# A change to a kernel

A Trainium2 kernel in raw Bass. Each change is traced through the code before it is run; then its result is given, and at the end why.

## The inputs

From the reference program:

~~~python
D_MODEL = 1024
BATCH = 1
SEQ = 512
DEPTH = 1
GRID_W = 64
CTX_LEN = 256
RET_HEADS = 4
RET_DK = 128
RET_DV = 128
RET_CHUNK = 128
GLA_HEADS = 4
GLA_DK = 64
GLA_DV = 128
GLA_RANK = 16
GLA_TAU = 16.0
GLA_CHUNK = 64
RET_WIDTH = RET_HEADS * RET_DV
GLA_WIDTH = GLA_HEADS * GLA_DV
D_MIX = RET_WIDTH + GLA_WIDTH
D_FF = 2816
N_MOD = 9
ROPE_BASE = 10000.0
EPS = 1e-6
IN_WIDTHS = (RET_HEADS * RET_DK, RET_HEADS * RET_DK, RET_WIDTH, RET_WIDTH,
             GLA_HEADS * GLA_DK, GLA_HEADS * GLA_DK, GLA_WIDTH, GLA_WIDTH, GLA_RANK, GLA_RANK)
IN_COLS = sum(IN_WIDTHS)
IN_SPLITS = tuple(int(v) for v in np.cumsum(IN_WIDTHS)[:-1])
N_ATTN_HEADS = 8
HEAD_DIM = 64
ATTN_WIDTH = N_ATTN_HEADS * HEAD_DIM
N_RG_BLOCKS = 8
RG_WIDTH = 512
RG_BLOCK = RG_WIDTH // N_RG_BLOCKS
MIX_WIDTH = ATTN_WIDTH + RG_WIDTH
IN_COLS_2 = 3 * ATTN_WIDTH + 2 * RG_WIDTH
DILATED_PATTERNS = ((128, 1), (512, 4), (2048, 16))
BAND_BLOCK = 64
ROPE_THETA = 10000.0
CONV_WIDTH = 4
RG_C = 8.0
def setup_inputs(seed=0):
    out = dict(first_inputs(seed))
    for name, value in second_inputs(seed + 1).items():
        if name != "x":
            out[name + "_2"] = value
    return out
def setup_inputs(seed=0):
    import zlib
    import numpy as np
    out = dict(_drawn_inputs(seed))
    spreads = {}
    factors = {'norm1_w': 5.843,
     'ret_norm_w': 6.61,
     'gla_norm_w': 6.976,
     'norm3_w': 6.271,
     'rg_a_b_2': 8.0,
     'rg_x_b_2': 8.0,
     'norm_cross_g_2': 8.0,
     'norm_mem_g_2': 6.988,
     'norm_mlp_g_2': 5.491}
    for name, (base, spread) in spreads.items():
        noise = np.random.default_rng([zlib.crc32(name.encode()), seed]).standard_normal(out[name].shape)
        drawn = base * np.exp(spread * noise) if base else spread * noise
        out[name] = jnp.asarray(drawn.astype(out[name].dtype))
    for name, factor in factors.items():
        out[name] = (out[name] * factor).astype(out[name].dtype)
    return out
~~~

## The kernel

This version passes the check below. Parts that the changes do not touch are left out, as marked.

~~~python
import math
from contextlib import ExitStack
import numpy as np
import concourse.bass as bass
from concourse import mybir
P = 128
D = 1024
KC = D // P
LAT, CTX = 512, 256
TOK = LAT + CTX
HALF = TOK // 2
DFF = 2816
# ... lines 13 to 16 left out
NMOD = 9
EPS = 1e-6
RING = 4
PANEL = KC * P
# ... lines 21 to 50 left out
P_CO = P_CQ + 4
P_MLP = P_CO + 4
N_PANELS = P_MLP + 2 * DFF2 // P
# ... lines 54 to 65 stand in the diff
WIN_ALONE = 18
WIN_CONTEXT = 16
FILL = (18, 19, 20, 21)
# ... lines 69 to 74 left out
DH = 64
# ... lines 76 to 82 left out
TILES = TOK // P
LT = LAT // P
HEADS = 4
LR_COLS = 48
LR_ROWS = 112
UW = 896
LEVELS = (1, 2, 4, 8, 16, 32, 64)
MASKED = len(LEVELS)
TOP = MASKED + 2
# ... lines 92 to 99 stand in the diff
    with ExitStack() as stack:
        KB = 1024
        origin = -(-nc.sbuf_base // 64) * 64
        def at(name, cols, offset, dt=f32, rows=P):
            return nc.alloc_sbuf_tensor_at(name, [rows, cols], dt, offset=origin + offset)
        R_RAW, R_HI, R_LO, R_XL, R_XC, R_H, R_G = 0, 16 * KB, 32 * KB, 48 * KB, 64 * KB, 72 * KB, 120 * KB
        R_TMP, R_ADA, R_VEC = 168 * KB, 180 * KB, 202 * KB
# ... lines 107 to 124 left out
        up_b = at("up_b", TOK, R_TMP)
        p7s = at("p7s", HALF, R_TMP + 6 * KB)
        s3 = at("s3", 512, R_TMP + 3 * KB)
        act_a = at("act_a", 2 * TOK, R_TMP)
        prod = at("prod", 2 * TOK, R_TMP + 6 * KB)
        ada_at = (R_MORE, R_H + 6 * KB, R_H + 30 * KB, R_G + 33 * KB, R_H + 15 * KB, R_H + 39 * KB, R_G, R_G + 8 * KB)
        ada_f = [at(f"ada_f{k}", KC * ADA_COLS, ada_at[k]) for k in range(KC)]
# ... lines 132 to 142 stand in the diff
        eps_t, zero_t, row_sel = eps_zero[:, 0:1], eps_zero[:, 1:2], eps_zero[:, 2:4]
        head_rms = at("head_rms", 2 * LT, R_VEC + 2336)
        rms = at("rms", LT + TILES, R_VEC + 5952)
        v_sum = at("v_sum", TILES * HEADS, R_VEC + 4992)
# ... lines 147 to 153 stand in the diff
        gg = at("gg", HEADS * LAT, R_G + 28 * KB)
        gf = at("gf", 2 * TOK, R_G + 36 * KB)
        gb = at("gb", 2 * TOK, R_G + 42 * KB)
        rv = at("rv", LT * 512, R_ADA)
        gv = at("gv", LT * 512, R_ADA + 8 * KB)
        gq = at("gq", 2 * LAT, R_ADA + 16 * KB)
# ... lines 160 to 186 left out
        s_gla = at("s_gla", 2 * TILES * LAT, R_G)
        ctx_k = [at(f"ctx_k{hp}", 2 * CTX, R_G + (12 + 12 * hp) * KB) for hp in range(2)]
        q_lv = at("q_lv", 2 * LAT, R_ADA)
        k_lv = at("k_lv", 2 * LAT, R_ADA + 4 * KB)
        d_lv = at("d_lv", 4 * LAT, R_H + 32 * KB)
        cum = at("cum", 4 * LAT, R_H + 40 * KB)
# ... lines 193 to 199 stand in the diff
        aq = at("aq", 4 * LAT, R_G)
        ak = at("ak", 4 * LAT, R_G + 8 * KB)
        av = at("av", LT * 512, R_G + 16 * KB)
        ru = at("ru", 4 * LAT, R_G + 24 * KB)
        ry = at("ry", 4 * LAT, R_G + 32 * KB)
        ck = at("ck", HEADS * CTX, R_G + 40 * KB)
        cv = at("cv", 2 * 512, R_G + 44 * KB)
        cs_in = at("cs_in", 2 * LAT, R_ADA)
        pos_i = at("pos_i", LAT, R_ADA + 4 * KB, i32)
        angle = at("angle", LAT, R_ADA + 6 * KB)
        turns = at("turns", LAT, R_ADA + 8 * KB)
        cs2 = at("cs2", 2 * LAT, R_TMP + 8 * KB)
        mem_sq = at("mem_sq", KC * CTX, R_ADA + 10 * KB)
        mem_sum = at("mem_sum", CTX, R_ADA + 18 * KB)
# ... lines 214 to 220 stand in the diff
        prob_b = at("prob_b", P_BUFS // 2 * LAT, R_XC)
        stat = at("stat", 3 * P_BUFS, R_ADA + 16 * KB)
        inv_diag = at("inv_diag", P_BUFS * P, R_ADA + 17 * KB)
        prob_t = [[at("prob_t00", LT * LAT, R_H + 32 * KB), at("prob_t01", LT * LAT, R_ADA)],
                  [at("prob_t10", LT * LAT, R_G + 24 * KB), at("prob_t11", LT * LAT, R_G + 32 * KB)]]
        uc = at("uc", 4 * LAT, R_ADA)
        rg_sb = at("rg_sb", 16 * P, R_ADA + 8 * KB)
# ... lines 228 to 232 left out
        ps = stack.enter_context(nc.psum_tensor("ps", [P, 8 * 512], f32))
        def bank(b, n=512, c0=0):
            return ps[:, b * 512 + c0:b * 512 + c0 + n]
        sems = {}
        def sem(name):
            sems[name] = stack.enter_context(nc.semaphore(name))
            return sems[name]
        raw_ready = [sem(f"raw_ready{s}") for s in range(RING)]
        hi_done, lo_done, panel_done = sem("hi_done"), sem("lo_done"), sem("panel_done")
        ada_ready = [sem(f"ada_ready{s}") for s in range(ADA_RING)]
# ... lines 243 to 249 stand in the diff
        condt_loaded, condt_ready, ada_mods = sem("condt_loaded"), sem("condt_ready"), sem("ada_mods")
        act_chain, dve_chain = sem("act_chain"), sem("dve_chain")
        mods_ready = sem("mods_ready")
        silu_done, up_evac, ghi_done, g_ready, down_evac = (sem(n) for n in ("silu_done", "up_evac", "ghi_done", "g_ready", "down_evac"))
        sq_ready, sum_done, stats_ready, root_ready, diag_ready, rstd_ready, xn_ready, hhi_done, h_ready = (
            sem(n) for n in ("sq_ready", "sum_done", "stats_ready", "root_ready", "diag_ready", "rstd_ready", "xn_ready", "hhi_done",
                             "h_ready"))
        out_done = sem("out_done")
        small_loaded = sem("small_loaded")
        mem_loaded, pos_loaded, win2_evac, cs_arg, cs_ready, rope2_done, bias_loaded, rg_loaded, cq_evac = (
            sem(n) for n in ("mem_loaded", "pos_loaded", "win2_evac", "cs_arg", "cs_ready", "rope2_done", "bias_loaded", "rg_loaded", "cq_evac"))
        a_scores, a_max, a_exp, a_prob, a_trans, a_copied, a_values = (
            sem(n) for n in ("a_scores", "a_max", "a_exp", "a_prob", "a_trans", "a_copied", "a_values"))
        rg_conv, rg_gates, rg_sig, rg_la, rg_exp, rg_v, rg_root, rg_hid = (
            sem(n) for n in ("rg_conv", "rg_gates", "rg_sig", "rg_la", "rg_exp", "rg_v", "rg_root", "rg_hid"))
        ls_exp, lsig_ready = sem("ls_exp"), sem("lsig_ready")
        lr_lo_done = sem("lr_lo_done")
        lr_split, lr_pe, lr_act, gate_act, gate_dve = (sem(n) for n in ("lr_split", "lr_pe", "lr_act", "gate_act", "gate_dve"))
        win_evac, rope_loaded, rope_done, u_loaded, masks_loaded = (
            sem(n) for n in ("win_evac", "rope_loaded", "rope_done", "u_loaded", "masks_loaded"))
        decay_made, exp_ready, s_ready, s_evac, pv_done = (sem(n) for n in ("decay_made", "exp_ready", "s_ready", "s_evac", "pv_done"))
        o_ready, o_copied, osq_ready, var_ready, oroot_ready, o_scaled, ohi_done, mix_ready = (
            sem(n) for n in ("o_ready", "o_copied", "osq_ready", "var_ready", "oroot_ready",
                             "o_scaled", "ohi_done", "mix_ready"))
        means_ready, rows_ready = sem("means_ready"), sem("rows_ready")
        mem_squared, mem_summed, mem_stats, mem_root, mem_inverse, mem_hi, mem_ready = (
            sem(n) for n in ("mem_squared", "mem_summed", "mem_stats", "mem_root", "mem_inverse", "mem_hi", "mem_ready"))
        lat_rows, gelu_done = sem("lat_rows"), sem("gelu_done")
        cum_ready, hdiag_ready, spread_ready = sem("cum_ready"), sem("hdiag_ready"), sem("spread_ready")
        rv_copied = sem("rv_copied")
        pair_rows = sem("pair_rows")
        last_ready = sem("last_ready")
        keys_ready = sem("keys_ready")
        h32_done, t_sums, t_rounded, t_ready, t4_rounded, t4_ready = (
            sem(n) for n in ("h32_done", "t_sums", "t_rounded", "t_ready", "t4_rounded", "t4_ready"))
        s_made, s_hi, s_lo, prod_done, seeded, x_silu, b_made, p1_made, g1_rounded, out_half = (
            sem(n) for n in ("s_made", "s_hi", "s_lo", "prod_done", "seeded", "x_silu", "b_made", "p1_made", "g1_rounded", "out_half"))
        qk_copied, v_centred = sem("qk_copied"), sem("v_centred")
        d_ready, x_ready, qk_ready, unit_ready, unit_dve, unit_act, ctx_arg, ctx_exp = (
            sem(n) for n in ("d_ready", "x_ready", "qk_ready", "unit_ready", "unit_dve", "unit_act", "ctx_arg", "ctx_exp"))
# ... lines 290 to 300 left out
        def apart_means():
            return ps[:, :].rearrange("p (t n) -> p t n", n=2 * 512)[:, :, 512:513].rearrange("p t o -> p (t o)")
# ... lines 303 to 312 left out
        def vcol(name, j=0, n=1):
            return vec[:, VEC_AT[name] + j:VEC_AT[name] + j + n]
# ... lines 315 to 334 left out
        norms = [Norm(0, TOK, (sc(0), sc(1)), (md(0, 0), md(1, 0))),
                 Norm(1, TOK, (sc(2), sc(3)), (md(0, 3), md(1, 3))),
                 Norm(2, LAT, (sc(4),), (md(0, 6),)),
                 Norm(3, LAT, (vc("final_norm_w"),), None, True),
                 Norm(4, LAT, (sc(0),), None),
                 Norm(5, LAT, (vc("norm_cross_g_2"),), None),
# ... lines 341 to 343 left out
        def hidden_groups():
            f, rows = 0, []
            f = FF
            for layer, (p0, T, sizes, gated) in ((1, (P_FFN2, LAT, FF_GROUPS, True)), (2, (P_MLP, LAT, (8,) * 4, False))):
                p, o = p0, L1_OUTS + (KC, 6 * KC)[layer - 1]
                for n, g in enumerate(sizes):
                    n_up = (2 if gated else 1) * g
                    rows.append(dict(layer=layer, n=n, T=T, g=g, gated=gated, p_up=p, p_down=p + n_up, f0=f, o0=o, last=n == len(sizes) - 1))
                    p += n_up + KC
                    f += g
                    o += KC
# ... lines 355 to 360 stand in the diff
            return L1_OUTS + {1: 0, 2: 1, 3: 4, 4: 4, 5: 5, 6: 6, 7: 10}[n] * KC
        def pair_group(m):
# ... lines 363 to 395 left out
        SELF = attention_items(8, aq, ak, av, DH, LAT, 0, 0, 12)
# ... lines 397 to 423 left out
            return 4 * ((u + 1) % 2) + 2 * a
        def scores_of(a):
# ... lines 426 to 431 stand in the diff
                h = slice(e * KC // 2 * CTX, (e + 1) * KC // 2 * CTX)
# ... lines 433 to 448 stand in the diff
                    sp.wait_ge(ada_used, ada_rows(k - ADA_RING + 1))
                sp.dma_start(ada_w[:, j * D:(j + 1) * D], ada_t[k]).then_inc(ada_ready[j], 16)
            def first_panel(p):
                s = p % RING
                if p >= RING:
                    sp.wait_ge(lo_done, p - RING + 1)
                    sp.dma_start(raw[:, s * PANEL:(s + 1) * PANEL], panels[p]).then_inc(raw_ready[s], 16)
# ... lines 456 to 459 left out
            first_panel(L1_DOWN[0])
            first_panel(L1_DOWN[0] + 1)
# ... lines 462 to 467 stand in the diff
                p0 = L1_DOWN[n] if kind == "d" else pair_panel(n)
                for p in range(p0, p0 + (4 if kind == "d" else 2)):
# ... lines 470 to 476 left out
            with sp.Fori(P_WIN // RING, N_PANELS // RING) as i:
                for s in range(RING):
                    sp.wait_ge(lo_done, (i - 1) * RING + s + 1)
                    sp.dma_start(raw[:, s * PANEL:(s + 1) * PANEL],
                                 panels[ds(i * RING + s, 1)].rearrange("a p n -> (a p) n")).then_inc(raw_ready[s], 16)
            for kc in range(KC):
                sp.wait_ge(xn_ready, norms[7].xn0 + kc + 1)
                sp.dma_start(out[0, :, kc * LAT:(kc + 1) * LAT], x_lat[:, kc * LAT:(kc + 1) * LAT]).then_inc(out_done, 16)
            sp.wait_ge(out_done, 16 * KC)
        @block.gpsimd
        def _(pool):
# ... lines 488 to 505 left out
            pool.memset(ones_k[:, :], 1.0 / D).then_inc(consts, 1)
            pool.memset(eps_t, EPS).then_inc(consts, 1)
# ... lines 508 to 546 left out
        def _(act):
            chain = [0]
            def link(ins):
                chain[0] += 1
                ins.then_inc(act_chain, 1)
                act.wait_ge(act_chain, chain[0])
            def round_panel(s, turn, p_done=None):
                act.wait_ge(raw_ready[s], turn * 16)
                if p_done is not None:
                    act.wait_ge(panel_done, done(p_done))
                sl = slice(s * PANEL, (s + 1) * PANEL)
                act.activation(whi[:, sl], raw[:, sl], ACT.Copy).then_inc(hi_done, 1)
            def round_ahead(p0, i, c):
                q = p0 + c + 2
                round_panel(q % RING, i + (q // RING + 1), i * RING + (q - RING))
            def square(m, kc):
                if m.n == 0:
# ... lines 564 to 572 stand in the diff
            def scaled_hi(m, kc):
                act.wait_ge(down_evac, x_final(m.n) + kc + 1)
                act.activation(split_of(m)[0][:, kc * LAT:(kc + 1) * LAT], x_lat[:, kc * LAT:(kc + 1) * LAT], ACT.Copy,
                               scale=m.A[0](kc)).then_inc(hhi_done, 1)
            def late_root(m):
                act.wait_ge(stats_ready, m.n + 1)
                act.activation(rms[:, 0:LT], bank(1, LT), ACT.Sqrt, bias=eps_t).then_inc(root_ready, 1)
            def square_both(kc):
                if kc >= 2:
                    act.wait_ge(sum_done, 3 * (KC - 1) + 2 * (kc - 1))
                x = x_lat[:, kc * LAT:(kc + 1) * LAT]
                plain, scaled = (act_a[:, 0:LAT], prod[:, TOK:TOK + LAT]) if kc == 0 else (a[:, 0:LAT] for a in squares)
                act.activation(plain, x, ACT.Square).then_inc(sq_ready, 1)
                act.activation(scaled, x, ACT.Square, scale=vcol("final_norm_w", kc)).then_inc(sq_ready, 1)
# ... lines 587 to 589 left out
            def memory_root():
                act.wait_ge(mem_stats, 1)
                act.activation(mem_rms[:, :], bank(7, 2), ACT.Sqrt, bias=eps_t).then_inc(mem_root, 1)
            def memory_hi():
                for kc in range(KC):
                    act.activation(h_hi[:, KC * LAT + kc * CTX:KC * LAT + (kc + 1) * CTX], x_ctx[:, kc * CTX:(kc + 1) * CTX], ACT.Copy,
                                   scale=vcol("norm_mem_g_2", kc)).then_inc(mem_hi, 1)
            def mix_root():
                act.wait_ge(means_ready, 1)
                act.activation(rms[:, 0:2 * LT], rms[:, 0:2 * LT], ACT.Sqrt).then_inc(root_ready, 2)
# ... lines 600 to 602 left out
            def norm_parts(m):
                act.wait_ge(stats_ready, m.n + 1)
                act.activation(rms[:, 0:TILES], bank(4, TILES), ACT.Sqrt, bias=eps_t).then_inc(root_ready, 1)
                for j, (_, n, c0, _) in enumerate(m.segs()):
# ... lines 607 to 611 left out
                    if j == 0:
                        round_panel((P_WIN + 3) % RING, (P_WIN + 3) // RING + 1, P_WIN - 1)
                        split_gates()
            def split_gates():
                act.wait_ge(small_loaded, 64)
                raw_parts = lr_raw[:, :].rearrange("p (k c) -> p k c", c=LR_COLS)
                act.activation(lr_parts[:, :, LR_COLS:64], raw_parts[:, :, 16:32], ACT.Copy)
# ... lines 619 to 631 stand in the diff
                    act.wait_ge(xn_ready, m.xn0 + kc + 1)
                    b = (kc % 2) * TOK
                    for j, (_, n, c0, _) in enumerate(m.segs()):
                        o = h_hi[:, m.at(kc, c0):m.at(kc, c0) + n]
                        if m.B is None:
                            ins = act.activation(o, prod[:, b + c0:b + c0 + n], ACT.Copy)
                        else:
# ... lines 639 to 652 stand in the diff
            def hidden_up(G):
                T, cols = G["T"], token_cols(G["T"])
                per_f = 2 if G["gated"] else 1
                f_per = RING // per_f
                def hidden(i, early=False):
                    for u in range(f_per):
                        if not (early and u == 0):
# ... lines 660 to 664 left out
                        if not G["gated"]:
                            act.wait_ge(up_evac, f + 3)
                            act.activation(prod[:, b:b + T], act_a[:, b:b + T], ACT.Square)
                            act.activation(g_hi[:, ds(fo, T)], act_a[:, b:b + T], ACT.Square).then_inc(ghi_done, 1)
# ... lines 669 to 675 left out
                        act.activation(g_hi[:, ds(fo, T)], prod[:, b:b + T], ACT.Copy).then_inc(ghi_done, 1)
                apart = G["n"] == 0 and G["layer"] == 2
# ... lines 678 to 681 left out
            def first_rounded(f):
                act.wait_ge(panel_done, done(2 * f))
                act.wait_ge(up_evac, f + 2)
                act.activation(columns_of(act_a, 0, TOK), outputs(4 * (f % 2), TOK), ACT.Silu).then_inc(silu_done, 1)
# ... lines 686 to 689 left out
                act.activation(g1_hi[:, f * TOK:(f + 1) * TOK], prod[:, 0:TOK], ACT.Copy).then_inc(ghi_done, 1)
# ... lines 691 to 798 left out
            def head_root(j):
                act.wait_ge(var_ready, j + 1)
                c = j % 2 * LT
                act.activation(head_rms[:, c:c + LT], bank(4, LT, c), ACT.Sqrt, bias=eps_t, scale=float(D // P)).then_inc(oroot_ready, 1)
# ... lines 803 to 820 left out
            def gate_unit(n):
# ... lines 822 to 826 left out
                for b in range(2):
                    ins = act.activation(y[:, b * HALF:(b + 1) * HALF], bank(1 + 4 * hp + 2 * b, HALF), ACT.Identity,
                                         bias=vcol(("gla_gate_b_f", "gla_gate_b_b")[d], hp))
# ... lines 830 to 947 left out
            def context_factors(hp):
# ... lines 949 to 954 left out
                act.activation(x[:, LAT:2 * LAT], suf[:, :], ACT.Exp).then_inc(x_ready, 1)
            def factors(hp, u):
# ... lines 957 to 960 left out
                act.activation(v[:, :, 1, :], v[:, :, 1, :], ACT.Exp).then_inc(x_ready, 1)
# ... lines 962 to 998 left out
            def pair_root(hp):
                act.wait_ge(var_ready, HEADS + hp + 1)
                act.activation(head_rms[:, :], bank(NORM_BANKS[0], 2 * LT), ACT.Sqrt, bias=eps_t, scale=float(D // P)).then_inc(oroot_ready, 1)
# ... lines 1002 to 1006 left out
            def input_projection2():
                act.wait_ge(mem_ready, 1)
                act.wait_ge(cs_arg, 1)
                act.dma_start(rg_sb[:, :], rg_w).then_inc(rg_loaded, 16)
                act.dma_start(bias_sb[:, :], window_bias).then_inc(bias_loaded, 16)
# ... lines 1012 to 1049 left out
            def rg_step(c, step):
# ... lines 1051 to 1060 left out
                elif step == 1:
                    act.wait_ge(rg_la, c + 1)
                    link(act.activation(rg_t[:, :], rg_r[:, :], ACT.Tanh))
                    act.activation(rg_r[:, :], rg_r[:, :], ACT.Exp, scale=-1.0).then_inc(rg_exp, 1)
                else:
                    act.wait_ge(rg_v, c + 1)
                    act.activation(rg_t[:, :], rg_t[:, :], ACT.Sqrt).then_inc(rg_root, 1)
# ... lines 1068 to 1072 left out
            def exponential(A, n):
# ... lines 1074 to 1081 left out
                act.activation(row, src, ACT.Exp, bias=stat[:, sl:sl + 1],
                               scale=-1.0 if A is SELF else r_cols[:, it:it + 1],
# ... lines 1084 to 1127 left out
            def cross_queries():
                for j in range(4):
                    q = P_CQ + j + 2
                    round_panel(q % RING, q // RING + 1, q - RING)
                    if j == 0:
# ... lines 1133 to 1155 stand in the diff
            first_layer()
            norm_parts(norms[1])
# ... lines 1158 to 1161 left out
            act.dma_start(x_ctx[:, :], mem_t).then_inc(mem_loaded, 16)
            act.dma_start(pos_i[:, :], positions.partition_broadcast(P)).then_inc(pos_loaded, 16)
# ... lines 1164 to 1196 left out
        def _(dve):
            chain = [0]
            def link(ins):
                chain[0] += 1
                ins.then_inc(dve_chain, 1)
                dve.wait_ge(dve_chain, chain[0])
            def ada_products(k, w, rows, rows_done):
                for r in range(rows):
                    dve.wait_ge(ada_used, rows_done + r)
                    dve.scalar_tensor_tensor(out=ada_prod[:, :], in0=w, scalar=1.0, in1=cond_b[:, r * D:(r + 1) * D], op0=ALU.mult,
                                             op1=ALU.mult, accum_out=mods[:, r * NMOD * KC + k:r * NMOD * KC + k + 1]).then_inc(ada_used, 1)
# ... lines 1208 to 1218 left out
            def add_squares(m, kc):
                if kc == KC - 1 and m.apart:
                    dve.sem_inc(sum_done, 1)
                    return
                dve.wait_ge(sq_ready, m.n * KC + kc + 1)
                if kc >= 2:
                    dve.wait_ge(sum_done, m.n * (KC - 1) + kc - 1)
                dve.tensor_tensor(act_a[:, 0:m.T], act_a[:, 0:m.T], squares[kc % 2][:, 0:m.T], ALU.add).then_inc(sum_done, 1)
            def add_both(kc):
                dve.wait_ge(sq_ready, 3 * KC + 2 * kc + 2)
                if kc >= 2:
                    dve.wait_ge(sum_done, 3 * (KC - 1) + 2 * (kc - 1))
                dve.tensor_tensor(act_a[:, 0:LAT], act_a[:, 0:LAT], squares[0][:, 0:LAT], ALU.add).then_inc(sum_done, 1)
                dve.tensor_tensor(prod[:, TOK:TOK + LAT], prod[:, TOK:TOK + LAT], squares[1][:, 0:LAT], ALU.add).then_inc(sum_done, 1)
            def token_factors(m):
                if m.n == 4:
                    dve.wait_ge(stats_ready, 5)
                    link(dve.tensor_scalar(rms[:, 0:LT], bank(5, LT), EPS, None, ALU.add))
                    dve.scalar_tensor_tensor(rms[:, LT:2 * LT], rms[:, 0:LT], EPS, bank(5, LT, LT), ALU.mult, ALU.add)\
                        .then_inc(means_ready, 1)
                    dve.wait_ge(root_ready, 5)
                    dve.reciprocal(rms[:, 0:2 * LT], rms[:, 0:2 * LT]).then_inc(diag_ready, 2)
                    return
                n = m.T // P
                dve.wait_ge(root_ready, m.n + 1)
                if m.n == 5:
                    link(dve.reciprocal(rms[:, 0:n], rms[:, 0:n]))
                    dve.tensor_scalar(r_cols[:, 0:LT], rms[:, 0:n], float(P) ** -0.5, None, ALU.mult)
                    link(dve.tensor_scalar(r_cols[:, LT:2 * LT], rms[:, 0:n], -float(P) ** -0.5, None, ALU.mult))
                    return
                dve.reciprocal(rms[:, 0:n], rms[:, 0:n]).then_inc(diag_ready, 1)
# ... lines 1250 to 1254 left out
            def norm_parts(m):
                token_factors(m)
                dve.wait_ge(rstd_ready, m.spreads + 1)
                for j, (xs, n, c0, _) in enumerate(m.segs()):
                    for kc in range(KC + 1):
# ... lines 1260 to 1263 left out
                        if kc > 0:
# ... lines 1265 to 1269 left out
                            dve.scalar_tensor_tensor(h_lo[:, sl], prod[:, b:b + n], m.B[j](k), h_hi[:, sl].bitcast(f32), ALU.add, ALU.subtract)\
# ... lines 1271 to 1274 left out
            def low_gates():
                dve.wait_ge(lr_split, 1)
# ... lines 1277 to 1289 stand in the diff
                        for j, (xs, n, c0, _) in enumerate(m.segs()):
                            o = xs[:, kc * n:(kc + 1) * n] if m.last else prod[:, b + c0:b + c0 + n]
# ... lines 1292 to 1309 left out
            def modulation(k):
                both = mods[:, :].rearrange("p (r m) -> p r m", r=2)
                bias = vcol("ada_b", 0, 2 * KC)[:, k:k + KC + 1:KC].rearrange("p (o q) -> p o q", o=1).broadcast_to([P, 2, 2])
                dve.wait_ge(ada_mods, k + 1)
                dve.tensor_tensor(both[:, :, k:k + KC + 1:KC], bank(5, 4, 4 * k).rearrange("p (q r) -> p r q", r=2), bias, ALU.add)\
                    .then_inc(mods_ready, 1)
                dve.wait_ge(mods_ready, k + 1)
                link(dve.scalar_tensor_tensor(scales[:, 0:2 * KC].rearrange("p (j c) -> p j c", j=2)[:, :, k], both[:, :, KC + k], 1.0,
                                              vcol("norm1_w", k).broadcast_to([P, 2]), ALU.add, ALU.mult))
# ... lines 1319 to 1333 left out
            def final_rows():
                dve.wait_ge(rstd_ready, 5)
                for kc in range(KC):
                    x = x_lat[:, kc * LAT:(kc + 1) * LAT]
                    dve.scalar_tensor_tensor(x, x, vcol("final_norm_w", kc), bank(3), ALU.mult, ALU.mult).then_inc(xn_ready, 1)
            def hidden_up(G):
                T, cols = G["T"], token_cols(G["T"])
                per_f = 2 if G["gated"] else 1
                f_per = RING // per_f
                with dve.Fori(0, G["g"] // f_per) as i:
                    for u in range(f_per):
# ... lines 1345 to 1350 left out
                        if G["gated"]:
                            dve.tensor_tensor(columns_of(prod, b, T), columns_of(act_a, b, T), outputs(4 * u + 2, T), ALU.mult).then_inc(up_evac, 1)
# ... lines 1353 to 1374 left out
            def first_output(f):
# ... lines 1376 to 1378 left out
                dve.tensor_tensor(columns_of(prod, 0, TOK), columns_of(act_a, 0, TOK), outputs(4 * (f % 2) + 2, TOK), ALU.mult).then_inc(up_evac, 1)
                dve.wait_ge(ghi_done, f + 1)
                sl = slice(f * TOK, (f + 1) * TOK)
                dve.tensor_tensor(g1_lo[:, sl], prod[:, 0:TOK], g1_hi[:, sl].bitcast(f32), ALU.subtract).then_inc(g_ready, 1)
# ... lines 1383 to 1431 left out
            def second_norm_vectors():
                dve.wait_ge(ada_used, ada_rows(NMOD * KC))
# ... lines 1434 to 1507 left out
            def hidden_down(G):
                T = G["T"]
# ... lines 1510 to 1838 left out
            def attention(A):
                if A is SELF:
                    dve.wait_ge(bias_loaded, 16)
                scale = float(A["dk"]) ** -0.5
                for n in range(A["n"] + 1):
# ... lines 1844 to 1859 left out
                    if n >= 1:
# ... lines 1861 to 1865 left out
                        if A is SELF:
                            dve.tensor_scalar(inv_diag[:, sl * P:(sl + 1) * P], ident[:, :], inv, None, ALU.mult).then_inc(a_prob, 1)
# ... lines 1868 to 1888 left out
                link(dve.tensor_scalar(o, u_in, w[2], vcol("conv_b_2", c), ALU.mult, ALU.add))
# ... lines 1890 to 1919 left out
                dve.tensor_tensor(o_lo[:, sl], ru[:, c * LAT:(c + 1) * LAT], o_hi[:, sl].bitcast(f32), ALU.subtract).then_inc(mix_ready, 1)
            dve.sem_inc(up_evac, 2)
# ... lines 1922 to 1935 stand in the diff
            input_projection()
            retention()
# ... lines 1938 to 1978 left out
        def _(pe):
# ... lines 1980 to 2009 left out
            def late_stats(m):
                pe.wait_ge(sum_done, (m.n + 1) * (KC - 1))
                if m.n == 4:
# ... lines 2013 to 2015 left out
                    ins.then_inc(stats_ready, 2)
# ... lines 2017 to 2019 left out
                ins.then_inc(stats_ready, 1)
# ... lines 2021 to 2040 left out
            def spread(out, c):
                return pe.transpose(out, rms[:, c:c + 1].broadcast_to([P, P]), ident[:, :])
# ... lines 2043 to 2049 stand in the diff
                    for t in range(LT):
                        ins = pe.matmul(bank(2 * t + 1, 1), squares[(KC - 1) % 2][:, t * P:(t + 1) * P], ones_k[:, 0:1],
                                        start=False, stop=True)
                ins.then_inc(stats_ready, 1)
# ... lines 2054 to 2061 left out
            def modulation_rows(k):
                pe.wait_ge(ada_loaded[k], 16)
                for kc in range(KC):
                    j = kc % 4
                    ins = pe.matmul(ps[32 * j:32 * j + 32, 4 * 512 + k % 2 * ADA_COLS:4 * 512 + (k % 2 + 1) * ADA_COLS], cond_w[:, kc * 32:(kc + 1) * 32],
                                    ada_f[k][:, kc * ADA_COLS:(kc + 1) * ADA_COLS], start=kc < 4, stop=kc >= 4)
                ins.then_inc(ada_rows_done, 1)
            def modulation_columns(k):
                pe.wait_ge(ada_copied, k + 1)
                if k:
                    pe.wait_ge(mods_ready, k)
# ... lines 2073 to 2092 stand in the diff
                        pe.wait_ge(h_ready, kc + 1)
                        w = slice(c * PANEL + kc * P, c * PANEL + (kc + 1) * P)
                        for j, (wt, a) in enumerate(((whi, h_hi), (whi, h_lo), (wlo, h_hi))):
                            for b, c0, n in halves(TOK):
                                ins = pe.matmul(bank(2 * c + b, n), wt[:, w], a[:, hidden_at(kc, c0):hidden_at(kc, c0) + n],
# ... lines 2098 to 2105 stand in the diff
                    if part:
                        pe.wait_ge(lo_done, s + 1)
# ... lines 2108 to 2279 left out
            def project(n, b0, last_use):
                kind, first, n_p = WIN[n]
                T = TOK if kind in ("rk", "gk") else LAT
# ... lines 2283 to 2640 left out
def shape_tables():
# ... lines 2642 to 2645 left out
    for p, d in enumerate(rotary_order(2, 32)):
        pos = (tok // 64) if d < 64 else (tok % 64)
        angle[p] = pos * np.float32(freqs[d % 32])
        sign[p] = -1.0 if d % 64 < 32 else 1.0
    rope_grid = np.concatenate([np.cos(angle), sign * np.sin(angle)], axis=1)
    p = np.arange(P)[:, None]
    u_tab = np.arange(UW)[None, :] - 384 - p
    i = np.arange(P)[None, :]
# ... lines 2654 to 2660 stand in the diff
    pp = np.array([[inv_freq[d % 32], -1.0 if d < 32 else 1.0] for d in order], np.float32)
    i, j = np.arange(LAT)[:, None], np.arange(LAT)[None, :]
    times = sum(((i - j) % dil == 0) & (abs(i - j) <= window // 2) for window, dil in ((128, 1), (512, 4), (2048, 16)))
    bias = np.where(times > 0, np.log(np.maximum(times, 1)) * DH ** 0.5, -1e30)
    bias = bias.reshape(LT, P, LAT).transpose(1, 0, 2).reshape(P, LT * LAT)
    return {"rope_pp_h": pp, "window_bias": bias.astype(np.float32)}
def kernel(**inputs):
# ... lines 2668 to 2671 left out
    def columns(a):
        return a.reshape(-1, P).T
    a = {k: np.asarray(v) for k, v in inputs.items()}
    vecs = np.zeros((P, N_VEC), np.float32)
# ... lines 2676 to 2680 left out
    panels = np.zeros((N_PANELS, P, PANEL), np.float32)
    at = [0]
# ... lines 2683 to 2757 left out
    rg_w = np.zeros((P, 2, 2, 4, P), np.float32)
    for z in range(2):
        for g, name in enumerate(("rg_a_w_2", "rg_x_w_2")):
            for n in range(8):
                r = slice(64 * (n % 2), 64 * (n % 2) + 64)
                rg_w[r, z, g, n // 2, r] = a[name][0, z, n]
    cond = np.concatenate([a["c"][0], a["c_ctx"]])
    lr_w, gate_w = np.zeros((P, KC, LR_COLS), np.float32), np.zeros((LR_ROWS, 512), np.float32)
    for d, name in enumerate(("gla_gate_w_f", "gla_gate_w_b")):
        lr_w[:, :, 32 * d:32 * d + 16] = w[:, 3584 + 16 * d:3600 + 16 * d].reshape(KC, P, 16).transpose(1, 0, 2)
        for r in (32 * d, 64 + 32 * d):
# ... lines 2769 to 2787 stand in the diff
        "rg_w": rg_w.reshape(P, 16 * P),
    }
    nc = bacc.Bacc("TRN2", target_bir_lowering=False, num_devices=1, dynamic_dma_scratch_size=1024)
    args = [nc.dram_tensor(n, v.shape, mybir.dt.from_np(v.dtype), kind="ExternalInput").ap() for n, v in arrays.items()]
    out = nc.dram_tensor("out", (1, P, KC * LAT), mybir.dt.float32, kind="ExternalOutput").ap()
    build(nc, *args, out)
# ... lines 2794 to 2796 left out
~~~

## The check

Each version is built for the chip and then run in the instruction-level simulator with its race detector on. The run must end, and the outputs must be finite and agree with the reference within bounds. A version can fail by a data race, a semaphore race, a deadlock, NaN or inf, wrong values, a read of memory that it has not written, or a refusal by the build. The simulator fills memory that was never written with NaN and refuses most reads of bytes that still belong to an earlier tile.

## Change 1, to the kernel above

~~~diff
--- before.py
+++ after.py
@@ -54,12 +54,13 @@
 assert all(p % RING == 0 for p in (P_WIN, P_WOUT, P_FFN2, P_WIN2, P_WOUT2, P_CQ, P_CO, P_MLP, N_PANELS))
 VEC_WIDTHS = dict(norm1_w=8, norm2_w=8, norm3_w=8, final_norm_w=8, norm_mix_g_2=8, norm_cross_g_2=8, norm_mem_g_2=8,
                   norm_mlp_g_2=8, norm_final_g_2=8, ada_b=72, ret_norm_w=4, gla_norm_w=4, gla_gate_b_f=2,
-                  gla_gate_b_b=2, conv_b_2=4, conv_w_2=16, rg_a_b_2=8, rg_x_b_2=8, rg_lambda_2=8)
+                  gla_gate_b_b=2, conv_b_2=4, conv_w_2=16, rg_a_b_2=8, rg_x_b_2=8)
 VEC_AT, _n = {}, 0
 for _k, _w in VEC_WIDTHS.items():
     VEC_AT[_k] = _n
     _n += _w
 N_VEC = _n
+N_EARLY = N_VEC + 16 + 128 + 16
 WIN = [("rq", 0, 1), ("rq", 1, 1), ("rq", 2, 1), ("rq", 3, 1), ("rg", 4, 1), ("rg", 5, 1), ("rg", 6, 1), ("rg", 7, 1),
        ("rk", 8, 1), ("rk", 9, 1), ("rk", 10, 1), ("rk", 11, 1), ("rv", 12, 4), ("gv", 16, 4), ("gk", 20, 1), ("gk", 21, 1),
        ("gq", 22, 1), ("gq", 23, 1), ("gg", 24, 1), ("gg", 25, 1), ("gg", 26, 1), ("gg", 27, 1)]
@@ -92,8 +93,8 @@
 UNITS = TOP + 2
 assert 2 ** TOP == LAT
 SWAP16 = [(i + 16) % 32 for i in range(32)]
-def build(nc, x_t, ctx_t, cond, ada_t, vecs, panels, lr_w, gate_w, decays, rope_grid, u_tab, level_masks, diag2, ident_h,
-          ada_p, cond_t, mem_t, positions, rope_pp_h, window_bias, rg_w, out):
+def build(nc, x_t, ctx_t, cond, ada_t, early_h, panels, lr_w, gate_w, rope_grid, u_tab, level_masks, diag2,
+          ada_p, mem_t, positions, rope_pp_h, window_bias, rg_w, out):
     f32, f32r, bf16, i32 = mybir.dt.float32, mybir.dt.float32r, mybir.dt.bfloat16, mybir.dt.int32
     ACT, ALU, AX = mybir.ActivationFunctionType, mybir.AluOpType, mybir.AxisListType
     ds = bass.ds
@@ -132,11 +133,12 @@
         ada_row = [at(f"ada_row{b}", ADA_COLS, R_G + (16 + b) * KB) for b in range(2)]
         ada_w = at("ada_w", ADA_RING * D, R_ADA)
         cond_b = at("cond_b", 2 * D, R_ADA + 12 * KB)
-        cond_s = at("cond_s", 2 * KC, R_ADA + 21 * KB)
+        early = at("early", N_EARLY, R_VEC)
+        cond_s = at("cond_s", 2 * KC, R_VEC + (N_VEC + 16 + P) * 4)
         cond_w = at("cond_w", 32 * KC, R_ADA + 20 * KB)
         ada_prod = at("ada_prod", D, R_ADA + 20 * KB, bf16)
         vec = at("vec", N_VEC, R_VEC)
-        mods = at("mods", 2 * NMOD * KC, R_VEC + 800)
+        mods = at("mods", 2 * NMOD * KC, R_VEC + 5120)
         scales = at("scales", 5 * KC, R_VEC + 1408)
         gates = at("gates", 4 * KC, R_VEC + 1664)
         eps_zero = at("eps_zero", 4, R_VEC + 1792)
@@ -147,7 +149,7 @@
         ones_k = at("ones_k", P, R_VEC + 1824)
         lr_raw = at("lr_raw", KC * LR_COLS, R_VEC + 2368)
         gate_sb = [at("gate_sb_f", 256, R_VEC + 3904, rows=LR_ROWS), at("gate_sb_b", 256, R_MORE + 13824, rows=LR_ROWS)]
-        ident = at("ident", P, R_VEC + 5440)
+        ident = at("ident", P, R_VEC + (N_VEC + 16) * 4)
         rq = at("rq", HEADS * LAT, R_G)
         rk = at("rk", HEADS * TOK, R_G + 8 * KB)
         rg = at("rg", HEADS * LAT, R_G + 20 * KB)
@@ -193,7 +195,7 @@
         suf = at("suf", LAT, R_TMP + 8 * KB)
         masks = at("masks", 7 * P, R_XC, i32)
         diag2_sb = at("diag2_sb", P, R_XC + 3584)
-        lsig = at("lsig", 16, R_VEC + 1568)
+        lsig = at("lsig", 16, R_VEC + N_VEC * 4)
         nlsig_both = at("nlsig_both", 8, R_VEC + 1632)
         nlsig, lsig_ctx = nlsig_both[:, 0:4], nlsig_both[:, 4:8]
         ls_tmp = at("ls_tmp", 4 * 16, R_TMP + 11 * KB + 512)
@@ -214,7 +216,7 @@
         mem_rms = at("mem_rms", 2, R_VEC + 5088)
         r_mem = at("r_mem", CTX, R_ADA + 21 * KB)
         r_lat = at("r_lat", LAT, R_TMP + 4 * KB)
-        rope_decay = at("rope_decay", 6, R_VEC + 1376)
+        rope_decay = at("rope_decay", 6, R_VEC + 1568)
         rope_pp, nlsig_ctx = rope_decay[:, 0:2], rope_decay[:, 2:6]
         bias_sb = at("bias_sb", LT * LAT, R_MORE)
         prob_a = at("prob_a", P_BUFS // 2 * LAT, R_ADA + 8 * KB)
@@ -243,7 +245,7 @@
         ada_used = sem("ada_used")
         x_loaded = [sem("x_loaded0"), sem("x_loaded1")]
         vec_loaded, cond_loaded, consts = sem("vec_loaded"), sem("cond_loaded"), sem("consts")
-        first_loaded, sel_ready = sem("first_loaded"), sem("sel_ready")
+        sel_ready = sem("sel_ready")
         cond_ready = sem("cond_ready")
         ada_loaded = [sem(f"ada_loaded{kc}") for kc in range(KC)]
         ada_rows_done, ada_copied = sem("ada_rows_done"), sem("ada_copied")
@@ -355,6 +357,7 @@
             return rows
         GROUPS = hidden_groups()
         squares = [prod[:, 0:TOK], act_a[:, TOK:2 * TOK]]
+        first_squares = [a[:, b * TOK:(b + 1) * TOK] for a in (act_a, prod) for b in range(2)]
         def ada_rows(k):
             return 2 * min(k, ADA_BOTH) + max(k - ADA_BOTH, 0)
         def x_final(n):
@@ -426,6 +429,7 @@
             return s_gla[:, a * TILES * LAT:(a + 1) * TILES * LAT].rearrange("p (j i) -> p j i", j=TILES)
         @block.sync
         def _(sp):
+            sp.dma_start(early[:, :], early_h).then_inc(vec_loaded, 16)
             for e in range(2):
                 h = slice(e * KC // 2 * LAT, (e + 1) * KC // 2 * LAT)
                 sp.dma_start(x_lat[:, h], x_t[:, h]).then_inc(x_loaded[e], 16)
@@ -433,16 +437,12 @@
                 sp.dma_start(x_ctx[:, h], ctx_t[:, h]).then_inc(x_loaded[e], 16)
             for k in range(KC):
                 sp.dma_start(ada_f[k][:, :], ada_p[k]).then_inc(ada_loaded[k], 16)
-                if k == 1:
+                if k == 0:
                     for s in range(2):
                         sp.dma_start(raw[:, s * PANEL:(s + 1) * PANEL], panels[s]).then_inc(raw_ready[s], 16)
             for s in range(2, RING):
                 sp.dma_start(raw[:, s * PANEL:(s + 1) * PANEL], panels[s]).then_inc(raw_ready[s], 16)
             sp.dma_start(cond_b[:, :], cond.partition_broadcast(P)).then_inc(cond_loaded, 16)
-            sp.dma_start(lr_raw[:, :], lr_w).then_inc(small_loaded, 16)
-            for d in range(2):
-                sp.dma_start(gate_sb[d][:, :], gate_w[:, d * 256:(d + 1) * 256]).then_inc(small_loaded, 16)
-            sp.dma_start(rope_pp[:, :], rope_pp_h).then_inc(small_loaded, 16)
             def ada_load(k):
                 j = (k - ADA_PE) % ADA_RING
                 if k >= ADA_PE + ADA_RING:
@@ -462,6 +462,10 @@
             ada_load(ADA_PE + 7)
             first_panel(L1_DOWN[0] + 2)
             first_panel(L1_DOWN[0] + 3)
+            sp.dma_start(lr_raw[:, :], lr_w).then_inc(small_loaded, 16)
+            for d in range(2):
+                sp.dma_start(gate_sb[d][:, :], gate_w[:, d * 256:(d + 1) * 256]).then_inc(small_loaded, 16)
+            sp.dma_start(rope_pp[:, :], rope_pp_h).then_inc(small_loaded, 16)
             late = []
             for st in STAGES[L1_SIZES[0] + 1:]:
                 kind, n = st
@@ -564,9 +568,11 @@
                     act.wait_ge(x_loaded[kc // (KC // 2)], 32)
                 else:
                     act.wait_ge(down_evac, x_final(m.n) + kc + 1)
-                if kc >= 3:
+                if m.n == 0 and kc >= 4:
+                    act.wait_ge(sum_done, kc - 3)
+                elif m.n and kc >= 3:
                     act.wait_ge(sum_done, m.n * (KC - 1) + kc - 2)
-                buf = act_a[:, 0:TOK] if kc == 0 else squares[kc % 2]
+                buf = first_squares[kc % 4] if m.n == 0 else act_a[:, 0:TOK] if kc == 0 else squares[kc % 2]
                 for xs, n, c0, _ in m.segs():
                     ins = act.activation(buf[:, c0:c0 + n], xs[:, kc * n:(kc + 1) * n], ACT.Square)
                 ins.then_inc(sq_ready, 1)
@@ -619,13 +625,16 @@
                 act.activation(lr_parts[:, :, 0:LR_COLS], raw_parts, ACT.Copy).then_inc(lr_split, 1)
             def norm(m):
                 act.wait_ge(stats_ready, m.n + 1)
-                means = apart_means() if m.apart else bank(5, m.T // P, 64)
-                act.activation(rms[:, 0:m.T // P], means, ACT.Sqrt, bias=eps_t).then_inc(root_ready, 1)
                 if m.n == 0:
+                    act.activation(rms[:, 0:4], ps[:, 0:4 * 512].rearrange("p (t n) -> p t n", n=512)[:, :, 0], ACT.Sqrt, bias=eps_t)
+                    act.activation(rms[:, 4:TILES], ps[:, 6 * 512:8 * 512].rearrange("p (t n) -> p t n", n=512)[:, :, 0], ACT.Sqrt, bias=eps_t)\
+                        .then_inc(root_ready, 1)
                     modulation_row(0)
+                    round_panel(1, 1)
                     modulation_row(1)
-                    round_panel(0, 1)
-                    round_panel(1, 1)
+                else:
+                    means = apart_means() if m.apart else bank(5, m.T // P, 64)
+                    act.activation(rms[:, 0:m.T // P], means, ACT.Sqrt, bias=eps_t).then_inc(root_ready, 1)
                 if m.last:
                     return
                 for kc in range(KC):
@@ -639,14 +648,13 @@
                             ins = act.activation(o, prod[:, b + c0:b + c0 + n], ACT.Identity, bias=m.B[j](kc))
                     ins.then_inc(hhi_done, 1)
                     if m.n == 0:
+                        if kc + 2 < KC:
+                            modulation_row(kc + 2)
                         for j, (_, n, c0, _) in enumerate(m.segs()):
                             ins = act.activation(h32[kc][:, c0:c0 + n], prod[:, b + c0:b + c0 + n], ACT.Identity, bias=m.B[j](kc))
                         ins.then_inc(h32_done, 1)
-                    if m.n == 0 and kc + 2 < KC:
-                        modulation_row(kc + 2)
-                if m.n == 0:
-                    round_panel(2, 1)
-                    round_panel(3, 1)
+                    if m.n == 0 and kc in (KC - 3, KC - 2):
+                        round_panel(kc - 3, 1)
             def modulation_row(k):
                 act.wait_ge(ada_rows_done, k + 1)
                 act.activation(ada_row[k % 2][:, :], bank(4, ADA_COLS, k % 2 * ADA_COLS), ACT.Copy).then_inc(ada_copied, 1)
@@ -1133,23 +1141,16 @@
                         late_root(norms[5])
                     act.wait_ge(panel_done, done(P_CQ + j))
                     act.activation(aq[:, j * LAT:(j + 1) * LAT], bank(2 * j), ACT.Copy).then_inc(cq_evac, 1)
-            act.dma_start(cond_s[:, :], cond_t).then_inc(condt_loaded, 16)
-            act.dma_start(vec[:, :], vecs).then_inc(vec_loaded, 16)
-            act.dma_start(lsig[:, 0:8], decays.partition_broadcast(P)).then_inc(first_loaded, 16)
-            act.dma_start(ident[:, :], ident_h).then_inc(first_loaded, 16)
-            act.preload_act_table_set("exp_and_others")
             act.wait_ge(vec_loaded, 16)
-            act.wait_ge(first_loaded, 32)
-            link(act.activation(lsig[:, 8:16], vcol("rg_lambda_2", 0, 8), ACT.Copy))
-            link(act.activation(ls_tmp[:, 0:16], lsig[:, :], ACT.Abs))
-            act.activation(ls_tmp[:, 0:16], ls_tmp[:, 0:16], ACT.Exp, scale=-1.0).then_inc(ls_exp, 1)
-            act.wait_ge(condt_loaded, 16)
             act.wait_ge(consts, 4)
             act.activation(cond_w[:, :].rearrange("p (k c) -> p k c", c=32)[:, :, 0:2], cond_s[:, :].rearrange("p (k r) -> p k r", r=2),
                            ACT.Silu).then_inc(condt_ready, 1)
+            link(act.activation(ls_tmp[:, 0:16], lsig[:, :], ACT.Abs))
+            act.activation(ls_tmp[:, 0:16], ls_tmp[:, 0:16], ACT.Exp, scale=-1.0).then_inc(ls_exp, 1)
             act.preload_act_table_set("sqrt_and_others")
             for kc in range(KC):
                 square(norms[0], kc)
+            round_panel(0, 1)
             norm(norms[0])
             act.wait_ge(cond_loaded, 16)
             act.activation(cond_b[:, :], cond_b[:, :], ACT.Silu).then_inc(cond_ready, 1)
@@ -1277,13 +1278,14 @@
                 raw_parts = lr_raw[:, :].rearrange("p (k c) -> p k c", c=LR_COLS)
                 dve.tensor_tensor(lr_parts[:, :, 64:LR_ROWS], raw_parts, lr_parts[:, :, 0:LR_COLS].bitcast(f32), ALU.subtract).then_inc(lr_lo_done, 1)
             def norm(m):
-                if m.n:
-                    token_factors(m)
+                token_factors(m)
+                if m.n == 0:
+                    modulation(0)
                 dve.wait_ge(rstd_ready, m.spreads + 1)
                 for kc in range(KC + 1):
                     if kc < KC:
                         b = (kc % 2) * TOK
-                        if m.n == 0:
+                        if m.n == 0 and kc:
                             modulation(kc)
                         if m.n == 0 and kc >= 2:
                             dve.wait_ge(h32_done, kc - 1)
@@ -1922,14 +1924,10 @@
             dve.sem_inc(g_ready, 2)
             dve.sem_inc(down_evac, KC)
             dve.wait_ge(vec_loaded, 16)
-            dve.wait_ge(first_loaded, 32)
             dve.tensor_reduce(out=row_sel, in_=ident[:, :].rearrange("p (j c) -> p c j", c=32)[:, 0:2, :], axis=AX.X, op=ALU.add)\
                 .then_inc(sel_ready, 1)
             log_sigmoids()
             dve.sem_inc(ada_used, 2 * ADA_PE)
-            for kc in range(1, KC):
-                add_squares(norms[0], kc)
-            token_factors(norms[0])
             norm(norms[0])
             first_layer()
             norm_parts(norms[1])
@@ -2043,7 +2041,7 @@
             def norm_means(m):
                 pe.wait_ge(sum_done, (m.n + 1) * (KC - 1))
                 for t in range(m.T // P):
-                    out = bank(2 * t + 1, 1) if m.apart else bank(5, 1, 64 + t) if m.n == 0 else bank(4, 1, t)
+                    out = bank(2 * t + 1, 1) if m.apart else bank(4, 1, t)
                     ins = pe.matmul(out, act_a[:, t * P:(t + 1) * P], ones_k[:, 0:1], start=True, stop=not m.apart)
                 if m.apart:
                     pe.wait_ge(sq_ready, (m.n + 1) * KC)
@@ -2073,20 +2071,31 @@
                 for q in range(2):
                     ins = pe.matmul(bank(5, 2, 4 * k + 2 * q), ada_row[k % 2][:, q * P:(q + 1) * P], row_sel, start=True, stop=True)
                 ins.then_inc(ada_mods, 1)
+            def first_sums(kc):
+                pe.wait_ge(sq_ready, kc + 1)
+                for t in range(TILES):
+                    ins = pe.matmul(bank(t if t < 4 else t + 2, 1), first_squares[kc % 4][:, t * P:(t + 1) * P], ones_k[:, 0:1],
+                                    start=kc == 0, stop=kc == KC - 1)
+                ins.then_inc(stats_ready if kc == KC - 1 else sum_done, 1)
             def head():
                 pe.wait_ge(consts, 4)
+                for kc in range(KC // 2):
+                    first_sums(kc)
                 pe.wait_ge(condt_ready, 1)
                 modulation_rows(0)
-                norm_means(norms[0])
-                pe.wait_ge(first_loaded, 32)
+                for kc in range(KC // 2, KC):
+                    first_sums(kc)
                 norm_spread(norms[0])
                 pe.wait_ge(sel_ready, 1)
                 modulation_columns(0)
                 modulation_rows(1)
                 modulation_columns(1)
+                modulation_rows(2)
                 for kc in range(KC):
+                    if kc and kc + 3 < KC:
+                        modulation_rows(kc + 3)
                     if kc + 2 < KC:
-                        modulation_rows(kc + 2)
+                        modulation_columns(kc + 2)
                     for c in range(2):
                         if kc == 0:
                             pe.wait_ge(lo_done, c + 1)
@@ -2098,8 +2107,8 @@
                                                 start=kc == 0 and j == 0, stop=kc == KC - 1 and j == 2)
                         if kc == KC - 1:
                             ins.then_inc(panel_done, 1)
-                        if c == 0 and kc + 2 < KC:
-                            modulation_columns(kc + 2)
+                    if kc == 0:
+                        modulation_rows(3)
             def rounded_first(s, cols, at_):
                 pe.wait_ge(hi_done, s + 1)
                 for part, (wt, acts) in enumerate(((whi, (h_hi, h_lo)), (wlo, (h_hi,)))):
@@ -2654,7 +2663,7 @@
     level_masks = np.concatenate([((p // (2 * h) == i // (2 * h)) & (p // h != i // h)) for h in LEVELS], axis=1)
     return {"rope_grid": rope_grid.astype(np.float32), "u_tab": u_tab.astype(np.float32),
             "level_masks": level_masks.astype(np.int32), "diag2": (2.0 * np.eye(P)).astype(np.float32),
-            "ident": np.eye(P, dtype=np.float32)}
+            }
 def window_tables():
     inv_freq = np.float32(10000.0) ** (-np.arange(32, dtype=np.float32) / np.float32(32))
     order = rotary_order(1, 32) * 2
@@ -2769,19 +2778,20 @@
             gate_w[r:r + 16, 256 * d:256 * d + 256] = a[name][0]
     ada_p = a["ada_w"][0][:, :ADA_PE * P].reshape(KC, P, 2, KC, P).transpose(3, 1, 0, 2, 4)
     ada_p = np.ascontiguousarray(ada_p).reshape(KC, P, KC * ADA_COLS)
+    decays = np.concatenate([a["ret_decay_f"][0], a["ret_decay_b"][0]])
+    early = np.concatenate([vecs, np.broadcast_to(decays, (P, 8)), columns(a["rg_lambda_2"]), np.eye(P, dtype=np.float32),
+                            cond.reshape(2, KC, P).transpose(2, 1, 0).reshape(P, 2 * KC)], axis=1).astype(np.float32)
     arrays = {
         "x_t": feature_major(a["x"][0]),
         "ctx_t": feature_major(a["ctx"][0]),
         "cond": cond,
         "ada_t": np.ascontiguousarray(a["ada_w"][0].T.reshape(NMOD * KC, P, D)),
-        "vecs": vecs,
+        "early_h": early,
         "panels": panels,
         "lr_w": lr_w.reshape(P, KC * LR_COLS),
         "gate_w": gate_w,
-        "decays": np.concatenate([a["ret_decay_f"][0], a["ret_decay_b"][0]]),
         **shape_tables(),
         "ada_p": ada_p,
-        "cond_t": np.ascontiguousarray(cond.reshape(2, KC, P).transpose(2, 1, 0).reshape(P, 2 * KC)),
         "mem_t": feature_major(a["mem_2"][0]),
         "positions": np.ascontiguousarray(a["positions_2"][0]),
         **window_tables(),
~~~

### Trace

**Step 1, hunks in order.**
- VEC_WIDTHS loses `rg_lambda_2`; N_EARLY is new.
- The `build` arguments change.
- `early` is new; `cond_s`, `mods`, `ident`, `lsig` and `rope_decay` move.
- `first_loaded` is dropped.
- `first_squares` gives four buffers over `act_a` and `prod`.
- SP loads `early` first. Panels 0 and 1 go out after k == 0. The four `small_loaded` DMAs move behind `first_panel(L1_DOWN[0] + 3)`.
- ACT `square` has new waits and buffers. `norm` reads six PSUM columns for norm 0, and `modulation_row` and `round_panel` calls are reordered.
- The ACT prologue is reordered.
- The DVE `add_squares` loop for norm 0 goes; `token_factors` moves into `norm`, and `modulation(0)` moves ahead of the `rstd_ready` wait there.
- PE gains `first_sums`, and `head` is reordered around `modulation_rows` and `modulation_columns`.
- The host packs `early_h`.

**Step 2, bytes in R_VEC.** The widths sum to 192, so `vec` takes 0..768 bytes and `lsig` 768..832. `ident` is at (192+16)*4 = 832..1344 and `cond_s` at 1344..1408. N_EARLY is 352 columns, 1408 bytes, ending where `scales` begins (1408..1568). `rope_decay` takes 1568..1592, below `nlsig_both` at 1632. `mods` is 144 floats, 5120..5696, after `mem_rms` (5088..5096) and before `rms` (5952). Among the printed tensors nothing overlaps. Whether a tensor in the left-out lines sits at 5120..5440 cannot be seen.

**Step 3, does the host order match?** The dict gives x_t, ctx_t, cond, ada_t, early_h, panels, lr_w, gate_w, then the four shape tables, ada_p, mem_t, positions, two window tables and rg_w. The signature lists the same order. The pieces of `early` are vecs 192, decays 8, lambda 8, eye 128, cond 16, which match `vec`, `lsig[0:8]`, `lsig[8:16]`, `ident` and `cond_s`. These agree.

**Step 4, who waits for `early`?** ACT and DVE wait `vec_loaded` at 16. PE loses `first_loaded`, but its first use of `ident` comes in `norm_spread`. That needs the rms values inverted by DVE in `token_factors`, and DVE has already waited for `vec_loaded`. The wait line inside `norm_spread` is left out, but that data dependency existed before the change.

**Step 5, `sum_done` and `stats_ready` counts.** `first_sums` increments `sum_done` for kc 0..6, giving 7, and `stats_ready` once at kc 7. The removed DVE loop also gave 7. ACT at kc = 4 waits for 1, so buffer 0 has been read; kc = 5 waits for 2; kc = 7 waits for 4. Reuse at distance four is held. Norm 1 starts from 7, as its formulas expect.

**Step 6, accumulator banks.** Tiles t = 0..3 use banks 0..3, and t = 4, 5 use banks 6 and 7. `modulation_rows(0)` uses bank 4 in between. The six groups stay in separate banks, so no start clears another's bits. ACT reads columns 0 of banks 0..3 and of 6 and 7 into `rms[:, 0:4]` and `rms[:, 4:6]`. The values are the token means.

**Step 7, what lies under the new square buffers?** `act_a` is R_TMP..+6144. `prod` is +6144..+12288. So `first_squares[3]` = `prod[:, TOK:2*TOK]` is +9216..+12288. `ls_tmp = at("ls_tmp", 4 * 16, R_TMP + 11 * KB + 512)` is +11776..+12032, inside it. The old buffers were `prod[:, 0:TOK]` (+6144..+9216) and `act_a`, which never reached these bytes while the squares were made.

At kc = 3, ACT writes `buf[:, c0:c0 + n]`. The context segment covers columns 512..767 of that half, bytes +11264..+12288, all of `ls_tmp`.

**Step 8, is that write ordered against the users of `ls_tmp`?** ACT writes `ls_tmp` with Abs and then Exp, `.then_inc(ls_exp, 1)`. The consumer is DVE's `log_sigmoids()`, called after the `row_sel` reduction. Its body is left out, but the `ls_exp` increment on the write of `ls_tmp[:, 0:16]`, and 64 columns for 16 values, show that another engine works there.

ACT then runs square 0, 1, 2, 3. The condition `if m.n == 0 and kc >= 4` gives no `sum_done` wait for kc = 3, only `x_loaded[0]` at 32, a DMA semaphore. No ACT wait on `lsig_ready` or any DVE semaphore is printed between the Exp and square(3). `sum_done` now comes from PE, so even later squares (kc = 7 writes the same bytes) get no edge from DVE. DVE may be reading or writing `ls_tmp` while ACT overwrites it. This is an unordered access on every schedule.

**Step 9, bank 4 in the new `head`.** `modulation_rows(k)` writes bank 4, half k % 2, after waiting only for `ada_loaded[k]`. ACT's `modulation_row(k)` reads that half after `ada_rows_done`. What holds rows(k+1) back is `modulation_columns(k)`, with `ada_copied` at k + 1.
- Prologue: rows(1), columns(1), rows(2). Copy 1 is finished, so this is safe.
- kc = 0: columns(2) waits for 3, then rows(3) at the end. This is safe.
- kc = 1: `if kc and kc + 3 < KC` issues rows(4) directly after rows(3); columns(3) follows it. ACT's copy of row 3 reads bank 4, columns 256..511, once rows(3) is done, while PE writes columns 0..255 of the same bank.
- kc = 2: rows(5) precedes columns(4), so it repeats with copy 4. The last trip is kc = 4, rows(7) against copy 6.

The output quadrants are 32j for j = 0..3, and the copy reads all 128 partitions. The Trainium skill's PSUM page says accesses by two engines to one bank and quadrant collide even on disjoint columns. Nothing orders these two. This is a second fault of the same kind, and a later one.

**Step 10, hang check.** DVE `modulation(0)` comes before the `rstd_ready` wait. PE issues the spread before columns(0), and the spread needs only `diag_ready`, already given. ACT row 0 follows `root_ready`; row 2 follows h_hi(0), which needs DVE's xn(0). columns(2) waits for that, and the chain has no cycle. ACT `round_panel` runs in the order 0, 1, 2 (kc 5), 3 (kc 6), so `hi_done` keeps its order.

**Step 11, moved loads and tables.** The `small_loaded` consumer is `split_gates` after `first_layer`; SP reaches the DMAs after panel waits that the first layer serves. The removed `exp_and_others` preload precedes a Silu. The later `cond_b` Silu follows Sqrt with no printed preload, so loads are placed automatically.

**Step 12, weighing.** Addresses, packing, counts and progress hold. The square into `prod`'s second half overlaps `ls_tmp` without any edge to DVE and is met first. The bank 4 overlap of rows(4) with the copy of row 3 follows. Both should be reported by the race detector, even if simulated timing kept the values right.

Verdict before the run: it fails with a data race (chance of passing: 5 in 100).

### Result

The version read memory that it had not written, or went out of bounds.

~~~text
RuntimeError: Attempt to read data for sbuf tensor ident_115 (id: 72) accessed memory that's potentially conflicting with
  - early_99 (line 105, 
~~~

## Trying a fix

The message refuses a read of `ident_115` (id 72) because its bytes conflict with `early_99`; line 105 is given for `early_99`, and the text is cut there. The change loads `vec`, the logits, the identity and the condition with one DMA into `early`, bytes 0..1408, but reads them through separate allocations: `vec` 0..768, `lsig` 768..832, `ident` 832..1344, `cond_s` 1344..1408. Waiting for `vec_loaded` does not change which tensor owns them. A repair has to read through the tensor written; slices of `early` keep the single load. The same ownership slip threatens `ls_tmp`, which step 8 found under `prod`: `mods` ends at 5696 and `rms` starts at 5952, exactly its 256 bytes. Step 9's bank 4 overlap needs the copy wait in `modulation_columns` before the next rows.

~~~diff
--- before.py
+++ after.py
@@ -135,8 +135,8 @@
         cond_b = at("cond_b", 2 * D, R_ADA + 12 * KB)
         early = at("early", N_EARLY, R_VEC)
-        cond_s = at("cond_s", 2 * KC, R_VEC + (N_VEC + 16 + P) * 4)
+        cond_s = early[:, N_VEC + 16 + P:N_EARLY]
         cond_w = at("cond_w", 32 * KC, R_ADA + 20 * KB)
         ada_prod = at("ada_prod", D, R_ADA + 20 * KB, bf16)
-        vec = at("vec", N_VEC, R_VEC)
+        vec = early[:, 0:N_VEC]
         mods = at("mods", 2 * NMOD * KC, R_VEC + 5120)
         scales = at("scales", 5 * KC, R_VEC + 1408)
@@ -150,5 +150,5 @@
         lr_raw = at("lr_raw", KC * LR_COLS, R_VEC + 2368)
         gate_sb = [at("gate_sb_f", 256, R_VEC + 3904, rows=LR_ROWS), at("gate_sb_b", 256, R_MORE + 13824, rows=LR_ROWS)]
-        ident = at("ident", P, R_VEC + (N_VEC + 16) * 4)
+        ident = early[:, N_VEC + 16:N_VEC + 16 + P]
         rq = at("rq", HEADS * LAT, R_G)
         rk = at("rk", HEADS * TOK, R_G + 8 * KB)
@@ -196,8 +196,8 @@
         masks = at("masks", 7 * P, R_XC, i32)
         diag2_sb = at("diag2_sb", P, R_XC + 3584)
-        lsig = at("lsig", 16, R_VEC + N_VEC * 4)
+        lsig = early[:, N_VEC:N_VEC + 16]
         nlsig_both = at("nlsig_both", 8, R_VEC + 1632)
         nlsig, lsig_ctx = nlsig_both[:, 0:4], nlsig_both[:, 4:8]
-        ls_tmp = at("ls_tmp", 4 * 16, R_TMP + 11 * KB + 512)
+        ls_tmp = at("ls_tmp", 4 * 16, R_VEC + 5696)
         aq = at("aq", 4 * LAT, R_G)
         ak = at("ak", 4 * LAT, R_G + 8 * KB)
@@ -2093,8 +2093,8 @@
                 modulation_rows(2)
                 for kc in range(KC):
+                    if kc + 2 < KC:
+                        modulation_columns(kc + 2)
                     if kc and kc + 3 < KC:
                         modulation_rows(kc + 3)
-                    if kc + 2 < KC:
-                        modulation_columns(kc + 2)
                     for c in range(2):
                         if kc == 0:
~~~

All four parts are now read through `early`, the tensor that the DMA writes. `ls_tmp` takes bytes that belonged to the old `ident`, so it leaves `prod` without meeting `mods` or `rms`. The swapped calls add no cycle: `modulation_columns(kc + 2)` needs only rows already issued. The remaining risks are a left-out use that needs a tensor handle instead of a slice, a tensor in 5120..5440 under `mods`, and some further fault that the early stop hid. Chance of passing: 77 in 100.

The patched version passed the check.

The pass confirms that the slices answer the refusal; the patched version was not run on a chip. The slices leave writer, bytes and wait as before. The try's "has to read through the tensor written" is too strong: a separate DMA into each old name would also answer the refusal, but would give up the single load. Nor is `ls_tmp` a case of "the same ownership slip": ACT writes it under its own name, and what step 8 found is a missing order before `prod` is written over it. The `ls_tmp` and bank 4 hunks do change the program, but no run tested either alone, and the first guesses at `log_sigmoids`. "needs only rows already issued" is false: `ada_copied` and `mods_ready` are also awaited. Rows kc + 3 no longer overlap the copy of row kc + 2.

## Why change 1 failed

The rule comes from the message and the stated check: most reads of bytes that still belong to an earlier tile are refused, however well they are ordered. Before the change `act.dma_start(ident[:, :], ident_h)` wrote the identity under its own name. After it, the `row_sel` reduction on DVE is likely the refused read, since PE's printed use comes later.

On a chip this read would get the right values: the host packs `np.eye` at those columns and the DMA's full 16 is awaited. For this fault only the checker objects. The repair's `ls_tmp` move and its bank 4 reorder concern other hazards.

The trace in hindsight. Step 2 went wrong: it placed `ident` inside the 1408 bytes of `early`, then wrote "Among the printed tensors nothing overlaps". Step 3 matched values and step 4 asked only which wait orders the read. No step asked under which name the bytes were written, though the stated refusal of another tile's bytes called for it. Step 12's "Addresses ... hold" repeats the error. Its claim that the `ls_tmp` overlap is met first and its verdict of a data race are wrong too: the run stopped at the refused read of `ident`.

Step 7's overlap of `first_squares[3]` with `ls_tmp` is correct in bytes. The body of `log_sigmoids` is not printed, so step 8's race with DVE is likely, and no run showed it. The patched version moves `ls_tmp` to `R_VEC + 5696`, clear of the squares.

Step 9's hazard follows from the printed lines and the PSUM page, and no run showed it. The patched version lacks it, as `modulation_columns(kc + 2)` now waits for the copy of row kc + 2 before `modulation_rows(kc + 3)`.

To carry over. When several loads are packed into one DMA, check for each old name whether it is a slice of the tensor that the DMA writes or a separate allocation at the same address. This simulator refuses most reads through the latter even when address, value and wait are right.
